# A change to a kernel

A Trainium2 kernel in raw Bass. Each change is traced through the code before it is run; then its result is given, and at the end why.

## The inputs

From the reference program:

~~~python
D_MODEL = 1024
BATCH = 1
SEQ = 1024
DEPTH = 2
DEC_BATCH = 1
DEC_SEQ = 32
PAST_LEN = 128
CHUNK = 64
N_MIXERS = 2
N_LAYERS_A = (DEPTH + 1) // 2
N_LAYERS_B = DEPTH // 2
A_HEADS = 16
A_HEAD_DIM = D_MODEL // A_HEADS
A_KV_HEADS = 4
A_GROUP = A_HEADS // A_KV_HEADS
IDX_HEADS = 8
IDX_DIM = 64
TOPK_MAX = 256
A_QBLOCK = CHUNK
A_Q_COLS = A_HEADS * A_HEAD_DIM
A_KV_COLS = A_KV_HEADS * A_HEAD_DIM
IDX_Q_COLS = IDX_HEADS * IDX_DIM
A_SPLITS = (A_Q_COLS, A_Q_COLS + A_KV_COLS, A_Q_COLS + 2 * A_KV_COLS,
            A_Q_COLS + 2 * A_KV_COLS + IDX_Q_COLS, A_Q_COLS + 2 * A_KV_COLS + IDX_Q_COLS + IDX_DIM)
A_IN_COLS = A_SPLITS[-1] + IDX_HEADS
IDX_SCALE = IDX_DIM ** -0.5 * IDX_HEADS ** -0.5
B_HEADS = 8
B_HEAD_DIM = D_MODEL // (2 * B_HEADS)
B_QBLOCK = 128
B_IN_COLS = 3 * B_HEADS * 2 * B_HEAD_DIM
D_FF = -(-8 * D_MODEL // (3 * 256)) * 256
PLE_DIM = 256
ALPHA = (2 * DEPTH) ** 0.25
BETA = (8 * DEPTH) ** -0.25
LN_EPS = 1e-5
_drawn_inputs = setup_inputs
def setup_inputs(seed: int = 0) -> dict:
    key = jax.random.key(seed)
    ks = jax.random.split(key, 24)
    n = jax.random.normal
    f32 = jnp.float32
    return {
        'x_prompt': n(ks[0], (BATCH, SEQ, D_MODEL), f32),
        'x_sample': n(ks[1], (DEC_BATCH, DEC_SEQ, D_MODEL), f32),
        'cache_a_k': n(ks[2], (N_LAYERS_A, DEC_BATCH, PAST_LEN, A_KV_HEADS, A_HEAD_DIM), f32),
        'cache_a_v': n(ks[3], (N_LAYERS_A, DEC_BATCH, PAST_LEN, A_KV_HEADS, A_HEAD_DIM), f32),
        'cache_a_kidx': n(ks[4], (N_LAYERS_A, DEC_BATCH, PAST_LEN, IDX_DIM), f32),
        'cache_b_k': n(ks[5], (N_LAYERS_B, DEC_BATCH, PAST_LEN, B_HEADS, 2 * B_HEAD_DIM), f32),
        'cache_b_v': n(ks[6], (N_LAYERS_B, DEC_BATCH, PAST_LEN, B_HEADS, 2 * B_HEAD_DIM), f32),
        'p_prompt': n(ks[7], (DEPTH, BATCH, SEQ, PLE_DIM), f32),
        'p_sample': n(ks[8], (DEPTH, DEC_BATCH, DEC_SEQ, PLE_DIM), f32),
        'a_w_in': n(ks[9], (N_LAYERS_A, D_MODEL, A_IN_COLS), f32) * D_MODEL ** -0.5,
        'a_w_out': n(ks[10], (N_LAYERS_A, A_Q_COLS, D_MODEL), f32) * (A_Q_COLS ** -0.5 * BETA),
        'b_w_in': n(ks[11], (N_LAYERS_B, D_MODEL, B_IN_COLS), f32) * D_MODEL ** -0.5,
        'b_lambda': n(ks[12], (N_LAYERS_B, 4, B_HEAD_DIM), f32) * 0.1,
        'b_subln': 1.0 + 0.02 * n(ks[13], (N_LAYERS_B, 2 * B_HEAD_DIM), f32),
        'b_w_out': n(ks[14], (N_LAYERS_B, 2 * B_HEADS * B_HEAD_DIM, D_MODEL), f32) * ((2 * B_HEADS * B_HEAD_DIM) ** -0.5 * BETA),
        'ffn_w13': n(ks[15], (DEPTH, D_MODEL, 2 * D_FF), f32) * D_MODEL ** -0.5,
        'ffn_w2': n(ks[16], (DEPTH, D_FF, D_MODEL), f32) * (D_FF ** -0.5 * BETA),
        'ple_w_proj': n(ks[17], (DEPTH, PLE_DIM, D_MODEL), f32) * (PLE_DIM ** -0.5 * BETA),
        'ple_w_gate': n(ks[18], (DEPTH, D_MODEL, D_MODEL), f32) * D_MODEL ** -0.5,
        'ln_gain': 1.0 + 0.02 * n(ks[19], (DEPTH, 2, D_MODEL), f32),
        'ln_bias': 0.02 * n(ks[20], (DEPTH, 2, D_MODEL), f32),
    }
def setup_inputs(seed=0):
    import zlib
    import numpy as np
    out = dict(_drawn_inputs(seed))
    spreads = {}
    factors = {}
    for name, (base, spread) in spreads.items():
        noise = np.random.default_rng([zlib.crc32(name.encode()), seed]).standard_normal(out[name].shape)
        drawn = base * np.exp(spread * noise) if base else spread * noise
        out[name] = __import__('jax').numpy.asarray(drawn.astype(out[name].dtype))
    for name, factor in factors.items():
        out[name] = (out[name] * factor).astype(out[name].dtype)
    return out
~~~

## The kernel

This version passes the check below. Parts that the changes do not touch are left out, as marked.

~~~python
import math
from contextlib import ExitStack
import concourse.bass as bass
from concourse import mybir
ALU = mybir.AluOpType
ACT = mybir.ActivationFunctionType
F32 = mybir.dt.float32
F32R = mybir.dt.float32r
BF16, I16, I32 = mybir.dt.bfloat16, mybir.dt.int16, mybir.dt.int32
P = 128
D = 1024
KC = D // P
# ... lines 13 to 18 stand in the diff
CHUNK = 64
KV = 4
IDXH, IDXD = 8, 64
TOPK, TOPK_SAMPLE = 256, (PAST + NEW) // 4
BH = 8
DFF = 2816
PLE = 256
DEPTH = 2
LIMIT = 99
ALPHA = (2 * DEPTH) ** 0.25
EPS = 1e-5
BIG = 1.0e30
BARRED = -3.0e38
TAKEN = -3.3e38
TAKEN_BELOW = -3.2e38
LOWEST = -3.4e38
TINY = 2.0 ** -126
SAMPLE_OUT = 81024
IDX_SCALE = IDXD ** -0.5 * IDXH ** -0.5
LAMBDA_INIT = 0.8 - 0.6 * math.exp(-0.3)
A_IN = 2120
QI0, KI0 = 1536, 2048
KEYCOLS = TOK + PAST
VBLK = QT + 2
# ... lines 43 to 47 left out
def logit_parts(tile):
    if tile == SAMPLE:
        return [(0, P, TOK), (P, NEW, SEQ)]
    L = keys_of(tile)
    return [(a, max(256, min(512, L - a)), a) for a in range(0, L, 512)]
def first_query(tile):
    return P * tile if tile < QT else TOK - P
class Core:
    pass
def ring_plan():
    phases = [("index", 1, [0, 1, 0, 1, 0]), ("attnA", 6, [0, 1]), ("outA", 1, [0, 1]),
# ... lines 59 to 61 left out
    base, plan = [0] * 4, {}
    for name, passes, slots in phases:
        plan[name] = (tuple(base), slots)
        for s in range(4):
            base[s] += passes * slots.count(s)
    return plan
PLAN = ring_plan()
def turn(phase, i, u):
    base, slots = PLAN[phase]
    s = slots[u]
    return s, i * slots.count(s) + (base[s] + slots[:u].count(s))
def load_unit(c, sp, phase, i, u, parts, kc):
    s, n = turn(phase, i, u)
    sp.wait_ge(c.split[s], 2 * n + 2)
    for dst, src in parts:
        sp.dma_start(dst(c.w_raw[s][:, 0:kc]), src).then_inc(c.loaded[s], 32 // len(parts))
def whole(t):
    return t
def split_unit(c, pool, phase, i, u, kc):
    s, n = turn(phase, i, u)
    pool.wait_ge(c.loaded[s], 32 * n + 32)
    pool.wait_ge(c.used[s], n + 1)
    nc = c.nc
    zero = c.zeros[:, :].rearrange("p (a b) -> p a b", a=1).to_broadcast([P, kc, P])
    nc.gpsimd.tensor_tensor(c.w_hi[s][:, 0:kc], c.w_raw[s][:, 0:kc], zero, ALU.add).then_inc(c.split[s], 1)
    pool.wait_ge(c.split[s], 2 * n + 3)
    nc.gpsimd.tensor_tensor(c.w_lo[s][:, 0:kc], c.w_raw[s][:, 0:kc], c.w_hi[s][:, 0:kc].bitcast(F32),
                            ALU.subtract).then_inc(c.split[s], 1)
def unit_ready(c, pe, phase, i, u):
    s, n = turn(phase, i, u)
    pe.wait_ge(c.split[s], 2 * n + 4)
    return s
def piece_done(c, mm, t, sem, s):
    mm.then_inc(sem, 1) if t < PIECES - 1 else mm.then_inc(c.used[s], 1)
def await_piece(c, eng, phase, i, u, t, sem, before):
    if t < PIECES - 1:
        eng.wait_ge(sem, 2 * before + t + 1)
    else:
        s, n = turn(phase, i, u)
        eng.wait_ge(c.used[s], n + 2)
def product(c, out, terms):
    last, n = None, 0
    for (wh, wl), (xh, xl) in terms:
        for w, x in ((wh, xh), (wh, xl), (wl, xh)):
            last = c.nc.tensor.matmul(out, w, x, start=(n == 0), stop=(n == 3 * len(terms) - 1))
            n += 1
    return last
def unit_product(c, out, s, kc, xh, xl, t, cols=P):
    return product(c, out, [((c.w_hi[s][:, k, 0:cols], c.w_lo[s][:, k, 0:cols]),
                             (xh[:, k, piece(t)], xl[:, k, piece(t)])) for k in range(kc)])
def piece(t):
# ... lines 113 to 227 stand in the diff
    kw_nat = c.at("kiw_nat", [P, 9, 72], F32, base + 21632)
# ... lines 229 to 265 stand in the diff
            mm = nc.tensor.transpose(bank(c, b)[0:n, 72 * at:72 * at + 72], kw[:, q:q + n], c.ident[0:72, 0:72])
# ... lines 267 to 284 stand in the diff
                nc.vector.tensor_copy(ki[64 * m:64 * m + 64, piece(t)], kw[0:64, piece(t)]).then_inc(s_k, 1)
        v.wait_ge(s_nt, 3)
        nc.vector.tensor_copy(kw_nat[:, 0:7, :], bank(c, 6, 504).rearrange("p (t n) -> p t n", n=72)).then_inc(s_nat, 1)
        nc.vector.tensor_copy(kw_nat[:, 7, :], bank(c, 7, 72)).then_inc(s_nat, 1)
        nc.vector.tensor_copy(kw_nat[0:NEW, 8, :], c.psum[0:NEW, 512 * 7 + 72:512 * 7 + 144]).then_inc(s_nat, 1)
        v.wait_ge(s_nat, 3)
# ... lines 291 to 296 stand in the diff
    nc = c.nc
    name = "attnA"
    no = c.phase_no
    keys = c.at("keysA", [P, 2, KEYCOLS], F32, A_BLOCKS["keys"])
    vals = c.at("valsA", [P, VBLK, KV, 65], F32, A_BLOCKS["vals"])
    v_col = c.at("v_colA", [P, TOK], F32, A_BLOCKS["v_col"])
    kc_nat = c.at("k_cacheA", [P, 256], F32, A_BLOCKS["v_col"] + 4 * 800)
    o_nat = c.at("o_natA", [P, 2, 2, 2, 64], F32, A_BLOCKS["v_col"])
    k_rows = c.at("k_rowsA", [P, 2, 4, P], F32, A_BLOCKS["rows"])
    tie = c.at("tieA", [P, SEQ], BF16, A_BLOCKS["rows"])
    rank = c.at("rankA", [P, SEQ], I16, A_BLOCKS["rows"] + 2048)
    small = A_BLOCKS["small"]
    def column(nm, dt=F32, n=6):
        nonlocal small
        t = c.at(nm + "A", [P, n], dt, small)
        small += 32
        return t
    count, bound, wanted, sign = column("count"), column("bound"), column("wanted"), column("sign")
    level, missed, level_bits = column("level"), column("missed"), column("level_bits", I32)
    above, top8, lowest, inverse = column("above"), column("top8", n=8), column("lowest", n=6), column("inverse", n=8)
    bits = level[:, :].bitcast(I32)
    assert small <= A_BLOCKS["shared"]
    sh = A_BLOCKS["shared"]
    relu = [c.at(f"relu{j}", [P, SEQ], F32, sh + 24480 + 4096 * j) for j in (0, 1)]
    junk = {t: c.at(f"junk{t}", [P, keys_of(t)], BF16, sh + 2048 * (t - 2)) for t in range(2, QT)}
    prob = c.at("probA", [P, 3, 2, SEQ], F32, sh)
    pt = c.at("ptA", [P, 4, 4, P], F32, sh + 24576)
    queries = c.o_col
    S = lambda n: c.sem(n + "A")
    s_dot, s_relu, s_acc, s_top = c.sem("dots"), c.sem("relu_done"), c.sem("scores_added"), c.sem("top_steps")
# ... lines 327 to 332 left out
    w = c.dram["a_w_in"][0].rearrange("(k p) n -> p k n", p=P)
# ... lines 334 to 338 left out
    subs = [(n, t, part) for n in range(12) for t in range(PIECES) for part in range(3)]
# ... lines 340 to 348 left out
        at = P * (QT - 1 - t) if t < QT else SEQ - 2 * P
# ... lines 350 to 377 left out
    def sync(sp):
        def weights(n):
            kind, x = UNITS[n]
            if kind == "Q":
                c2, h = x // 4, x % 4
                at = 512 * c2 + 64 * h
                parts = [(lambda t: t[:, :, 0:64], w[:, :, at:at + 64]),
                         (lambda t: t[:, :, 64:128], w[:, :, at + 256:at + 320])]
            else:
                at = (1024 if kind == "K" else 1280) + P * x
                parts = [(whole, w[:, :, at:at + P])]
            load_unit(c, sp, name, *unit(n), parts, KC)
        def k_out(x, r):
            k = 3 * x + r
            sp.wait_ge(s_rows, row_order.index((x, r)) + 1)
# ... lines 393 to 401 left out
        sp.wait_ge(c.phase_over, 3 * no)
        sp.dma_start(kc_nat[:, :], c.dram["cache_a_k"][0, 0].rearrange("s h d -> s (h d)")).then_inc(s_cache, 16)
        sp.dma_start(vals[:, VCACHE, :, 0:64], c.dram["cache_a_v"][0, 0]).then_inc(s_cache, 16)
# ... lines 405 to 413 left out
        for kv in range(KV):
            sp.dma_start(c.dram["new_a_v_prompt"][0, 0].rearrange("(t p) h d -> p t h d", p=P)[:, :, kv, :],
                         vals[:, 0:QT, kv, 0:64]).then_inc(s_vout, 16)
        sp.dma_start(c.dram["new_a_v_sample"][0, 0], vals[0:NEW, VNEW, :, 0:64]).then_inc(s_vout, 16)
# ... lines 418 to 420 left out
    def pool(g):
        for n in range(12):
            split_unit(c, g, name, *unit(n), KC)
    def tensor(pe):
# ... lines 425 to 437 left out
        def project(n, t, part):
            s = unit_ready(c, pe, name, *unit(n))
            q = 3 * n + t
            if part == 0 and q >= 3:
                pe.wait_ge(s_drained, q - 2)
            o = bank(c, 4 + q % 3, TP)
            terms = [(x, y, k) for k in range(KC) for x, y in ((c.w_hi, c.x_hi), (c.w_hi, c.x_lo), (c.w_lo, c.x_hi))]
            for j in range(8 * part, 8 * part + 8):
                x, y, k = terms[j]
                mm = nc.tensor.matmul(o, x[s][:, k, :], y[:, k, piece(t)], start=(j == 0), stop=(j == 23))
            if part == 2:
                piece_done(c, mm, t, s_piece, s)
            if (n, t, part) in ROWS_AFTER:
                turn_rows(*ROWS_AFTER[(n, t, part)])
        def turn_rows(n, r):
# ... lines 453 to 458 left out
            for j, t in enumerate(row_tiles(r)):
                cols = height(t)
                src = keys[:, x, P * t:P * t + cols] if kind == "K" else v_col[:, P * t:P * t + cols]
# ... lines 462 to 538 left out
    def scalar(act):
        def drain(n, t):
            kind, x = UNITS[n]
            q = 3 * n + t
            await_piece(c, act, name, *unit(n), t, s_piece, n)
            src = bank(c, 4 + q % 3, TP)
            if kind == "K":
                ins = nc.scalar.activation(keys[:, x, piece(t)], src, ACT.Copy)
            elif kind == "V":
                ins = nc.scalar.activation(v_col[:, piece(t)], src, ACT.Copy)
            else:
                c2, h = x // 4, x % 4
                ins = nc.scalar.activation(queries[:, 4 * c2 + 2 * (h % 2) + h // 2, piece(t)], src, ACT.Copy,
                                           scale=c.q_scale[:, x:x + 1])
            ins.then_inc(s_drained, 1)
        def rows(n, r):
            kind, x = UNITS[n]
            if kind == "K":
                return
            k = row_order.index((n, r))
            act.wait_ge(s_rt, k + 1)
            b = bank(c, 7)
            if r < 2:
                ins = nc.scalar.activation(vals[:, 4 * r:4 * r + 4, 2 * x:2 * x + 2, 0:64],
                                           b.rearrange("p (t h d) -> p t h d", t=4, h=2), ACT.Copy)
            else:
                ins = nc.scalar.activation(vals[0:NEW, VNEW, 2 * x:2 * x + 2, 0:64],
                                           b[0:NEW, 0:P].rearrange("p (h d) -> p h d", h=2), ACT.Copy)
            ins.then_inc(s_rows, 1)
# ... lines 568 to 590 left out
        def take_output(grp):
# ... lines 592 to 595 left out
            src = bank(c, 6 + grp % 2, 2 * P).rearrange("p (m q) -> p m q", m=2)[:, :, 0:n]
# ... lines 597 to 859 left out
def attention_b(c):
    nc = c.nc
    at = 0
# ... lines 863 to 872 left out
    vals = place("vals", [P, 2, VBLK, P], F32)
# ... lines 874 to 876 left out
    dist = place("dist", [P, SEQ + PAST + NEW], F32)
# ... lines 878 to 881 left out
    S = lambda n: c.sem(n + "B")
    s_piece, s_col, s_hi, s_drained = S("pieces"), S("columns_copied"), S("pieces_hi"), S("pieces_read")
# ... lines 884 to 893 left out
    V, K, Q = 0, 1, 2
# ... lines 895 to 919 left out
    def sync(sp):
        def weights(h, u):
            at = ((2 * D, D, 0)[u]) + P * h
            load_unit(c, sp, name, *unit(h, u), [(whole, w[:, :, at:at + P])], KC)
# ... lines 924 to 947 left out
    def pool(g):
        split_unit(c, g, name, 0, 0, KC)
        split_unit(c, g, name, 0, 1, KC)
        g.wait_ge(c.phase_over, 3 * no)
        nc.gpsimd.iota(dist[:, 0:SEQ], pattern=[[-1, SEQ]], base=SEQ - P, channel_multiplier=1,
                       allow_small_or_imprecise_dtypes=True).then_inc(s_iota, 1)
        nc.gpsimd.iota(dist[:, SEQ:], pattern=[[-1, PAST + NEW]], base=NEW, channel_multiplier=1,
                       allow_small_or_imprecise_dtypes=True).then_inc(s_iota, 1)
        for h in range(BH):
            for u in (V, K, Q):
                if (h, u) not in ((0, V), (0, K)):
                    split_unit(c, g, name, *unit(h, u), KC)
    def tensor(pe):
# ... lines 961 to 965 left out
        def project(h, u, t):
            s = unit_ready(c, pe, name, *unit(h, u))
            n = 3 * u + t
            b = piece_bank(h, u, t)
            before = [x for x in range(n) if piece_bank(h, x // 3, x % 3) == b]
            if before:
                bank_read(h, before[-1])
            elif h >= 1:
                bank_read(h - 1, 8)
            last = unit_product(c, bank(c, b, TP), s, KC, c.x_hi, c.x_lo, t)
            piece_done(c, last, t, s_piece, s)
# ... lines 977 to 1048 left out
    def scalar(act):
        def project(h, u, t):
            i, v = unit(h, u)
            await_piece(c, act, name, i, v, t, s_piece, 3 * h + u)
            src = bank(c, piece_bank(h, u, t), TP)
            if u == V:
                nc.scalar.activation(col[:, piece(t)], src, ACT.Copy).then_inc(s_col, 1)
            elif u == K:
                nc.scalar.activation(k_hi[:, h % 2, piece(t)], src, ACT.Copy).then_inc(s_hi, 1)
                nc.scalar.activation(col[:, piece(t)], src, ACT.Copy).then_inc(s_col, 1)
            else:
                nc.scalar.activation(q_hi[:, piece(t)], src, ACT.Copy, scale=-0.125 / slope(h)).then_inc(s_hi, 1)
        def rows(h, r):
            if r > 2:
                return
            act.wait_ge(s_rt, 6 * h + r + 1)
            b = bank(c, ROWS)
            if r == 0 and h >= 2:
                act.wait_ge(s_vout, 32 * (h - 1))
            if r < 2:
                nc.scalar.activation(vals[:, h % 2, 4 * r:4 * r + 4, :], b.rearrange("p (t d) -> p t d", t=4),
                                     ACT.Copy).then_inc(s_rows, 1)
            else:
                nc.scalar.activation(vals[0:NEW, h % 2, VNEW, :], b[0:NEW, 0:P], ACT.Copy).then_inc(s_rows, 1)
# ... lines 1073 to 1095 left out
        def take_output(g):
# ... lines 1097 to 1099 left out
            src = bank(c, 4)[P - n:P, 0:P]
# ... lines 1101 to 1118 left out
    def vector(v):
        def project(h, u, t):
            if u == V:
                return
            v.wait_ge(s_hi, 6 * h + 3 * (u - 1) + t + 1)
            src = bank(c, piece_bank(h, u, t), TP)
            if u == K:
                v.wait_ge(s_col, 6 * h + 3 + t + 1)
                nc.vector.tensor_tensor(k_lo[:, h % 2, piece(t)], src, k_hi[:, h % 2, piece(t)].bitcast(F32),
                                        ALU.subtract).then_inc(s_drained, 1)
            else:
                nc.vector.scalar_tensor_tensor(out=q_lo[:, piece(t)], in0=src, scalar=-0.125 / slope(h),
                                               in1=q_hi[:, piece(t)].bitcast(F32), op0=ALU.mult,
                                               op1=ALU.subtract).then_inc(s_drained, 1)
# ... lines 1133 to 1193 left out
def out_norm(c, kind):
    nc = c.nc
    A = kind == "A"
# ... lines 1197 to 1208 left out
    S = lambda n: c.shared_sem("out_" + n)
# ... lines 1210 to 1220 left out
    par = lambda kd, k: c.params[:, 32 * kd + 16 * layer + k:32 * kd + 16 * layer + k + 1]
    ORDER = (0, 1, 3, 2, 4, 5, 6, 7)
    def rows(t):
        return P if t < QT else NEW
    def tokens(t):
        return slice(P * t, P * t + rows(t))
# ... lines 1227 to 1232 left out
    def sync(sp):
# ... lines 1234 to 1246 left out
        for t in range(T):
# ... lines 1248 to 1251 left out
            if A:
                src = c.x_rows[P * t:P * t + P, :] if t < QT else c.dram["x_sample"][0]
            else:
                src = resid[tokens(t), :]
# ... lines 1256 to 1445 left out
def norm_tokens(c, layer):
# ... lines 1447 to 1455 left out
    S = lambda n: c.shared_sem("norm_" + n)
    s_par, s_t, s_st, s_mv, s_sd, s_co, s_n = (S(x) for x in ("gain_loaded", "y_turned", "y_stats", "y_moments", "y_root",
                                                              "y_coef", "y_normal"))
    s_g, s_x, s_bt, s_hi, s_lo = (S(x) for x in ("y_gained", "x_rows_done", "x_turned", "x_hi_new", "x_lo_new"))
    s_out = [S(f"x_rows_stored{j}") for j in range(3)]
    b_par, b_t, b_st, b_mv, b_sd, b_co, b_n, b_g, b_x, b_out = (layer * n for n in (32, T, 2 * T, T, T, 2 * T, T, T, T, 48))
    def rows(t):
        return P if t < QT else NEW
    def tokens(t):
        return slice(P * t, P * t + rows(t))
    def sync(sp):
        sp.dma_start(gain[:, :], c.dram["ln_gain"][layer, 1:2, :].to_broadcast([P, D])).then_inc(s_par, 16)
        sp.dma_start(shift[:, :], c.dram["ln_bias"][layer, 1:2, :].to_broadcast([P, D])).then_inc(s_par, 16)
        for t in range(T):
            sp.wait_ge(s_x, b_x + t + 1)
            if last_one:
                dst = c.dram["y_prompt"][0, tokens(t), :] if t < QT else c.dram["y_sample"][0]
            else:
                dst = c.x1[tokens(t), :]
            sp.dma_start(dst, xt[t % 3][0:rows(t), :]).then_inc(s_out[t % 3], 16)
        for j in range(3):
            sp.wait_ge(s_out[j], b_out + 48)
    def pool(g):
        g.wait_ge(s_par, b_par + 32)
        for t in range(T):
            n = rows(t)
            x = xt[t % 3][0:n, :]
            if last_one:
                g.wait_ge(s_g, b_g + t + 1)
            else:
                g.wait_ge(s_n, b_n + t + 1)
                nc.gpsimd.tensor_tensor(x, x, gain[0:n, :], ALU.mult).then_inc(s_g, 1)
                g.wait_ge(s_g, b_g + t + 1)
            nc.gpsimd.tensor_tensor(x, x, shift[0:n, :], ALU.add).then_inc(s_x, 1)
# ... lines 1490 to 1535 left out
    def vector(v):
# ... lines 1537 to 1550 left out
        for t in range(T + 2):
            if t < T:
# ... lines 1553 to 1563 left out
                nc.vector.scalar_tensor_tensor(out=coef[0:n, j, 2:3], in0=mv[0:n, j, 0:1], scalar=-1.0,
                                               in1=coef[0:n, j, 1:2], op0=ALU.mult, op1=ALU.mult).then_inc(s_co, 1)
# ... lines 1566 to 1573 left out
def ffn(c, layer):
# ... lines 1575 to 1580 left out
    S = lambda n: c.shared_sem("ffn_" + n)
    s_pn, s_pt, s_ph, s_pl = S("p_loaded"), S("p_transposed"), S("p_hi_done"), S("p_lo_done")
    s_gp, s_sg, s_pp, s_t, s_acc = S("gate_pieces"), S("gate_done"), S("ple_pieces"), S("gated"), S("ple_added")
# ... lines 1584 to 1596 left out
    def sync(sp):
        sp.wait_ge(c.phase_over, 3 * no)
        sp.dma_start(p_nat[:, 0:QT, :], c.dram["p_prompt"][layer, 0].rearrange("(t p) n -> p t n", p=P)).then_inc(s_pn, 16)
        sp.dma_start(p_nat[0:NEW, QT, :], c.dram["p_sample"][layer, 0]).then_inc(s_pn, 16)
# ... lines 1601 to 1611 left out
    def pool(g):
        with g.Fori(0, KC // 2) as i:
            for j in (0, 1):
                split_unit(c, g, ple, i, 2 * j, KC)
                split_unit(c, g, ple, i, 2 * j + 1, 2)
        with g.Fori(0, PAIRS) as i:
            for u in range(6):
                split_unit(c, g, fn, i, u, KC)
    def tensor(pe):
# ... lines 1621 to 1632 left out
        with pe.Fori(0, KC // 2) as i:
            for j in (0, 1):
                s = unit_ready(c, pe, ple, i, 2 * j)
                for t in range(PIECES):
                    pe.wait_ge(s_sg, b_sg + 6 * i + 3 * j + t + 1)
                    last = unit_product(c, bank(c, t, TP), s, KC, c.x_hi, c.x_lo, t)
                    piece_done(c, last, t, s_gp, s)
                s = unit_ready(c, pe, ple, i, 2 * j + 1)
                for t in range(PIECES):
                    pe.wait_ge(s_t, b_t + 6 * i + 3 * j + t + 1)
                    last = unit_product(c, bank(c, 3 + t, TP), s, 2, p_hi, p_lo, t)
                    piece_done(c, last, t, s_pp, s)
        pe.wait_ge(s_t, b_t + 3 * KC + 3)
        with pe.Fori(0, PAIRS) as i:
            for j in (0, 1):
                s = unit_ready(c, pe, fn, i, 2 * j)
                for t in range(PIECES):
# ... lines 1650 to 1652 left out
                    last = unit_product(c, bank(c, t, TP), s, KC, c.x_hi, c.x_lo, t)
                    piece_done(c, last, t, s_g, s)
                s = unit_ready(c, pe, fn, i, 2 * j + 1)
                for t in range(PIECES):
# ... lines 1657 to 1659 left out
                    last = unit_product(c, bank(c, 3 + t, TP), s, KC, c.x_hi, c.x_lo, t)
# ... lines 1661 to 1663 left out
            for t in range(PIECES):
                pe.wait_ge(s_hl, b_hl + 6 * i + 3 + t + 1 + 3)
                for m in range(KC):
# ... lines 1667 to 1675 left out
                    for j in (0, 1):
# ... lines 1677 to 1680 left out
                        if at_end:
                            mm.then_inc(c.used[s], 1)
                    if not at_end:
                        mm.then_inc(s_d, 1)
    def scalar(act):
        for k in (0, 1):
            for b in (0, 1):
                act.wait_ge(s_pt, b_pt + 2 * k + b + 1)
                nc.scalar.activation(p_hi[:, k, 512 * b:512 * b + 512], bank(c, 2 * k + b), ACT.Copy).then_inc(s_ph, 1)
        act.wait_ge(s_pt, b_pt + 5)
        nc.scalar.activation(p_hi[:, :, SEQ:TOK], bank(c, 4, 2 * NEW).rearrange("p (k t) -> p k t", k=2), ACT.Copy).then_inc(s_ph, 1)
        act.sem_inc(s_sg, 3)
        act.sem_inc(s_si, 3)
        with act.Fori(0, KC // 2) as i:
            for j in (0, 1):
                for t in range(PIECES):
                    await_piece(c, act, ple, i, 2 * j, t, s_gp, b_gp // 2 + 2 * i + j)
                    act.wait_ge(s_acc, b_acc + 6 * i + 3 * j + t + 1)
                    nc.scalar.activation(gate[:, 0, piece(t)], bank(c, t, TP), ACT.Sigmoid).then_inc(s_sg, 1)
        act.wait_ge(s_acc, b_acc + 3 * KC + 3)
        with act.Fori(0, PAIRS) as i:
            for j in (0, 1):
                for t in range(PIECES):
                    n = 6 * i + 3 * j + t
                    await_piece(c, act, fn, i, 2 * j, t, s_g, b_g // 2 + 2 * i + j)
                    act.wait_ge(s_hl, b_hl + n + 1)
                    nc.scalar.activation(gate[:, 0, piece(t)], bank(c, t, TP), ACT.Silu).then_inc(s_si, 1)
                for t in range(PIECES):
                    act.wait_ge(s_h, b_h + 6 * i + 3 * j + t + 1 + 3)
                    nc.scalar.activation(h_hi[:, j, piece(t)], gate[:, 1, piece(t)], ACT.Copy).then_inc(s_hh, 1)
    def vector(v):
        for k in (0, 1):
            for b in (0, 1):
                v.wait_ge(s_ph, b_ph + 2 * k + b + 1)
                nc.vector.tensor_tensor(p_lo[:, k, 512 * b:512 * b + 512], bank(c, 2 * k + b),
                                        p_hi[:, k, 512 * b:512 * b + 512].bitcast(F32), ALU.subtract).then_inc(s_pl, 1)
        v.wait_ge(s_ph, b_ph + 5)
        nc.vector.tensor_tensor(p_lo[:, :, SEQ:TOK], bank(c, 4, 2 * NEW).rearrange("p (k t) -> p k t", k=2),
                                p_hi[:, :, SEQ:TOK].bitcast(F32), ALU.subtract).then_inc(s_pl, 1)
        v.sem_inc(s_t, 3)
        v.sem_inc(s_acc, 3)
        v.sem_inc(s_h, 3)
        v.sem_inc(s_hl, 3)
        v.sem_inc(s_da, 24)
        with v.Fori(0, KC // 2) as i:
            for j in (0, 1):
                for t in range(PIECES):
                    n = 6 * i + 3 * j + t
                    await_piece(c, v, ple, i, 2 * j + 1, t, s_pp, b_pp // 2 + 2 * i + j)
                    v.wait_ge(s_sg, b_sg + n + 1 + 3)
                    g = gate[:, 0, piece(t)]
                    nc.vector.tensor_tensor(g, bank(c, 3 + t, TP), g, ALU.mult).then_inc(s_t, 1)
                    v.wait_ge(s_t, b_t + n + 1 + 3)
                    o = c.o_col[:, bass.ds(2 * i + j, 1), piece(t)]
                    nc.vector.scalar_tensor_tensor(out=o, in0=c.x_lo[:, bass.ds(2 * i + j, 1), piece(t)].bitcast(F32),
                                                   scalar=ALPHA, in1=g.rearrange("p (a t) -> p a t", a=1),
                                                   op0=ALU.mult, op1=ALU.add).then_inc(s_start, 1)
                    v.wait_ge(s_start, b_start + n + 1)
                    nc.vector.scalar_tensor_tensor(out=o, in0=c.x_hi[:, bass.ds(2 * i + j, 1), piece(t)].bitcast(F32),
                                                   scalar=ALPHA, in1=o, op0=ALU.mult, op1=ALU.add).then_inc(s_acc, 1)
        with v.Fori(0, PAIRS) as i:
            for j in (0, 1):
                for t in range(PIECES):
                    n = 6 * i + 3 * j + t
                    await_piece(c, v, fn, i, 2 * j + 1, t, s_u, b_u // 2 + 2 * i + j)
                    v.wait_ge(s_si, b_si + n + 1 + 3)
                    v.wait_ge(s_hl, b_hl + n + 1)
                    nc.vector.tensor_tensor(gate[:, 1, piece(t)], bank(c, 3 + t, TP), gate[:, 0, piece(t)],
                                            ALU.mult).then_inc(s_h, 1)
                    for done in ((), (0,), (1, 2))[t]:
                        v.wait_ge(s_hh, b_hh + 6 * i + 3 * j + done + 1)
                        nc.vector.tensor_tensor(h_lo[:, j, piece(done)], gate[:, 1, piece(done)],
                                                h_hi[:, j, piece(done)].bitcast(F32), ALU.subtract).then_inc(s_hl, 1)
            for t in range(PIECES):
                for m in range(KC):
                    if KC * t + m < 3 * KC - 1:
                        v.wait_ge(s_d, b_d + (3 * KC - 1) * i + KC * t + m + 1)
                    else:
                        s_, n_ = turn(fn, i, 5)
                        v.wait_ge(c.used[s_], n_ + 2)
                    o = c.o_col[:, m, piece(t)]
                    nc.vector.tensor_tensor(o, bank(c, (6 + m) % 8, TP), o, ALU.add).then_inc(s_da, 1)
# ... lines 1763 to 1767 left out
OUTS = [('y_prompt', (1, SEQ, D)), ('y_sample', (1, NEW, D)),
        ('new_a_k_prompt', (1, 1, SEQ, KV, 64)), ('new_a_v_prompt', (1, 1, SEQ, KV, 64)),
        ('new_a_kidx_prompt', (1, 1, SEQ, IDXD)),
        ('new_b_k_prompt', (1, 1, SEQ, BH, P)), ('new_b_v_prompt', (1, 1, SEQ, BH, P)),
# ... lines 1772 to 1774 left out
def program(nc, drams):
    with ExitStack() as ctx:
        c = Core()
        c.nc = nc
        c.dram = drams
        c.sem = lambda n: ctx.enter_context(nc.semaphore(n))
        shared = {}
        def shared_sem(n):
            if n not in shared:
                shared[n] = c.sem(n)
            return shared[n]
        c.shared_sem = shared_sem
        def sb(n, shape, dt=F32):
            return ctx.enter_context(nc.sbuf_tensor(n, shape, dt))
        c.x_rows = c.dram["x_prompt"].rearrange("b t d -> (b t) d")
        c.psum = ctx.enter_context(nc.psum_tensor("psum", [P, 8 * 512], F32))
        c.x_hi, c.x_lo = sb("x_hi", [P, KC, TOK], F32R), sb("x_lo", [P, KC, TOK], F32R)
        c.o_col = sb("o_col", [P, KC, TOK])
# ... lines 1793 to 1795 left out
        c.zeros, c.ident = sb("zeros", [P, 1]), sb("ident", [P, P])
        c.o_ms = sb("o_ms", [P, QT + 1, BH])
        c.q_scale = sb("q_scale", [P, 8])
        c.eps, c.neg_lam, c.rms_gain = sb("eps", [P, 1]), sb("neg_lam", [P, 1]), sb("rms_gain", [P, 1])
        c.params, c.idx_w = sb("params", [P, 66]), sb("idx_w", [P, 9, 8])
        c.end = nc.sbuf_usable_end
        c.base = (nc.sbuf_base + 63) // 64 * 64
        arena = sb("arena", [P, (c.end - c.base) // 4 - 16])
        c.at = lambda n, shape, dt, off: nc.alloc_sbuf_tensor_at(n, shape, dt, offset=c.base + off)
        bias_cols = bias_at(QT) + PAST + NEW
        c.bias_bytes = 4 * bias_cols
        for s in (0, 1):
            c.w_raw.append(c.at(f"w_raw{s + 2}", [P, KC, P], F32, 51456 + 4096 * s))
            c.w_hi.append(c.at(f"w_hi{s + 2}", [P, KC, P], F32R, 59648 + 4096 * s))
            c.w_lo.append(c.at(f"w_lo{s + 2}", [P, KC, P], F32R, 67840 + 4096 * s))
        c.bias = c.at("bias", [P, bias_cols], F32, 0)
        c.dist = c.at("dist", [P, SEQ], F32, (c.end - c.base - 4096) // 64 * 64)
        c.loaded, c.split, c.used = ([c.sem(f"{n}{s}") for s in range(4)] for n in ("w_loaded", "w_split", "w_used"))
        c.phase_over = c.sem("phase_over")
        c.phase_no = 0
        c.x1 = nc.dram_tensor("x1_rows", [TOK, D], F32, kind="Internal").ap()
        rows_flat = c.o_col[:, :, :].rearrange("p k t -> p (k t)")
# ... lines 1818 to 1824 stand in the diff
            c.phases.append(make(c, *args))
        def compute(eng, which):
            for n, phase in enumerate(c.phases):
                if phase[which]:
                    phase[which](eng)
                eng.drain().then_inc(c.phase_over, 1)
                eng.wait_ge(c.phase_over, 3 * n + 3)
                for also in phase[5:]:
                    also(eng)
        block = ctx.enter_context(nc.Block())
        @block.sync
        def _(sp):
            for phase in c.phases:
                if phase[0]:
                    phase[0](sp)
        @block.gpsimd
        def _(pool):
            for phase in c.phases:
                if phase[1]:
# ... lines 1844 to 1869 left out
~~~

## The check

Each version is built for the chip and then run in the instruction-level simulator with its race detector on. The run must end, and the outputs must be finite and agree with the reference within bounds. A version can fail by a data race, a semaphore race, a deadlock, NaN or inf, wrong values, a read of memory that it has not written, or a refusal by the build. The simulator fills memory that was never written with NaN and refuses most reads of bytes that still belong to an earlier tile.

## Change 1, to the kernel above

~~~diff
--- before.py
+++ after.py
@@ -13,6 +13,7 @@
 SEQ, NEW, PAST = 1024, 32, 128
 TOK = SEQ + NEW
 PIECES = 3
+SLOTS = 4
 TP = TOK // PIECES
 QT = SEQ // P
 SAMPLE = QT
@@ -113,115 +114,14 @@
     return slice(TP * t, TP * t + TP)
 def bank(c, b, n=512):
     return c.psum[:, 512 * b:512 * b + n]
-def load_x(c):
+A_BLOCKS = {"keys": 19072, "vals": 28544, "v_col": 38944, "rows": 43168, "small": 47264, "shared": 47776}
+def load_index(c):
     nc = c.nc
-    nat = c.at("x_nat", [P, 2, D], F32, 0)
-    par = c.at("ln_rows", [66, P], F32, 8192)
-    lam = c.at("lam_rows", [P, 4 * 64], F32, 8704)
-    lamp = c.at("lam_prod", [P, 64], F32, 9728)
-    lsum = c.at("lam_sum", [P, 4], F32, 9984)
-    s_nat = [c.sem("x_loaded0"), c.sem("x_loaded1")]
-    s_tail, s_par = c.sem("x_sample_loaded"), c.sem("params_loaded")
-    s_t, s_hi, s_lo = c.sem("x_transposed"), c.sem("x_hi_done"), c.sem("x_lo_done")
-    s_c, s_l = c.sem("const_steps"), c.sem("lambda_steps")
-    x = c.dram["x_prompt"].rearrange("b (t p) d -> (b t) p d", p=P)
-    def sync(sp):
-        sp.dma_start(nat[:, 0], x[0]).then_inc(s_nat[0], 16)
-        sp.dma_start(nat[:, 1], x[1]).then_inc(s_nat[1], 16)
-        sp.dma_start(par[0:32, :], c.dram["ln_gain"].rearrange("l w (k p) -> (l w k) p", p=P)).then_inc(s_par, 16)
-        sp.dma_start(par[32:64, :], c.dram["ln_bias"].rearrange("l w (k p) -> (l w k) p", p=P)).then_inc(s_par, 16)
-        sp.dma_start(par[64:65, :], c.dram["b_subln"]).then_inc(s_par, 16)
-        sp.dma_start(par[65:66, :], c.dram["b_subln"]).then_inc(s_par, 16)
-        sp.dma_start(lam[:, :], c.dram["b_lambda"].rearrange("l a d -> l (a d)").to_broadcast([P, 256])).then_inc(s_par, 16)
-        with sp.Fori(0, 3) as i:
-            for j in (0, 1):
-                sp.wait_ge(s_t, 4 * i + 2 * j + 6)
-                sp.dma_start(nat[:, j], c.x_rows[bass.ds(2 * P * i + P * (2 + j), P), :]).then_inc(s_nat[j], 16)
-        sp.wait_ge(s_t, 4 + 4 * 3 + 2)
-        sp.dma_start(nat[0:NEW, 0], c.dram["x_sample"].rearrange("b t d -> (b t) d")).then_inc(s_tail, 16)
-    def pool(g):
-        nc.gpsimd.memset(c.zeros[:, :], 0.0).then_inc(s_c, 1)
-        nc.gpsimd.memset(c.ident[:, :], 0.0).then_inc(s_c, 1)
-        nc.gpsimd.memset(c.eps[:, :], EPS).then_inc(s_c, 1)
-        g.wait_ge(s_c, 3)
-        nc.gpsimd.affine_select(out=c.ident[:, :], in_=c.ident[:, :], compare_op=ALU.not_equal, fill=1.0,
-                                base=0, pattern=[[-1, P]], channel_multiplier=1).then_inc(s_c, 1)
-        nc.gpsimd.iota(c.dist[:, :], pattern=[[-1, SEQ]], base=SEQ - P, channel_multiplier=1,
-                       allow_small_or_imprecise_dtypes=True).then_inc(s_c, 1)
-        for s in range(4):
-            g.sem_inc(c.split[s], 2)
-    def tensor(pe):
-        for s in range(4):
-            pe.sem_inc(c.used[s], 1)
-        pe.sem_inc(s_t, 4)
-        pe.wait_ge(s_c, 4)
-        with pe.Fori(0, 4) as i:
-            for j in (0, 1):
-                pe.wait_ge(s_nat[j], 16 * i + 16)
-                for b in (0, 1):
-                    pe.wait_ge(s_lo, 4 * i + 2 * j + b + 1)
-                    for k in range(4):
-                        mm = nc.tensor.transpose(bank(c, 2 * j + b)[:, P * k:P * k + P],
-                                                 nat[:, j, P * (4 * b + k):P * (4 * b + k) + P], c.ident[:, :])
-                    mm.then_inc(s_t, 1)
-        pe.wait_ge(s_tail, 16)
-        for k in range(KC):
-            mm = nc.tensor.transpose(bank(c, 4)[:, NEW * k:NEW * k + NEW], nat[0:NEW, 0, P * k:P * k + P],
-                                     c.ident[0:NEW, 0:NEW])
-        mm.then_inc(s_t, 1)
-        pe.wait_ge(s_par, 80)
-        nc.tensor.transpose(bank(c, 5)[:, 0:66], par[:, :], c.ident[0:66, 0:66]).then_inc(s_t, 1)
-    def places(i, j):
-        for b in (0, 1):
-            yield 2 * j + b, (slice(4 * b, 4 * b + 4), bass.ds(2 * P * i + P * j, P)), b
-    def scalar(act):
-        with act.Fori(0, 4) as i:
-            for j in (0, 1):
-                for bk, (ks, ts), b in places(i, j):
-                    act.wait_ge(s_t, 4 * i + 2 * j + b + 5)
-                    nc.scalar.activation(c.x_hi[:, ks, ts], bank(c, bk).rearrange("p (k t) -> p k t", k=4),
-                                         ACT.Copy).then_inc(s_hi, 1)
-        act.wait_ge(s_t, 21)
-        nc.scalar.activation(c.x_hi[:, :, SEQ:TOK], bank(c, 4, KC * NEW).rearrange("p (k t) -> p k t", k=KC),
-                             ACT.Copy).then_inc(s_hi, 1)
-        act.wait_ge(s_l, 2)
-        nc.scalar.activation(lsum[:, 2:4], lsum[:, 0:2], ACT.Exp).then_inc(s_l, 1)
-    def vector(v):
-        v.sem_inc(s_lo, 4)
-        for x in range(8):
-            for m in (0, 1):
-                head = 4 * (2 * (x // 4) + m) + x % 4
-                nc.vector.memset(c.q_scale[64 * m:64 * m + 64, x:x + 1], -0.125 * 2.0 ** ((head + 1) / 2))
-        with v.Fori(0, 4) as i:
-            for j in (0, 1):
-                for bk, (ks, ts), b in places(i, j):
-                    v.wait_ge(s_hi, 4 * i + 2 * j + b + 1)
-                    nc.vector.tensor_tensor(c.x_lo[:, ks, ts], bank(c, bk).rearrange("p (k t) -> p k t", k=4),
-                                            c.x_hi[:, ks, ts].bitcast(F32), ALU.subtract).then_inc(s_lo, 1)
-        v.wait_ge(s_hi, 17)
-        nc.vector.tensor_tensor(c.x_lo[:, :, SEQ:TOK], bank(c, 4, KC * NEW).rearrange("p (k t) -> p k t", k=KC),
-                                c.x_hi[:, :, SEQ:TOK].bitcast(F32), ALU.subtract).then_inc(s_lo, 1)
-        v.wait_ge(s_t, 22)
-        nc.vector.tensor_copy(c.params[:, :], bank(c, 5, 66)).then_inc(s_lo, 1)
-        v.wait_ge(s_lo, 22)
-        nc.vector.tensor_scalar(c.rms_gain[:, :], c.params[:, 64:65], 1.0 - LAMBDA_INIT, None,
-                                ALU.mult).then_inc(s_lo, 1)
-        v.wait_ge(s_c, 5)
-        nc.vector.scalar_tensor_tensor(out=c.dist[:, :], in0=c.dist[:, :], scalar=-1.0, in1=c.dist[:, :],
-                                       op0=ALU.mult, op1=ALU.max).then_inc(s_lo, 1)
-        v.wait_ge(s_par, 80)
-        for m in (0, 1):
-            nc.vector.tensor_tensor_reduce(lamp[:, :], lam[:, P * m:P * m + 64], lam[:, P * m + 64:P * m + P],
-                                           1.0, 0.0, ALU.mult, ALU.add, lsum[:, m:m + 1]).then_inc(s_l, 1)
-            v.wait_ge(s_l, m + 1)
-        v.wait_ge(s_l, 3)
-        nc.vector.tensor_tensor(c.neg_lam[:, :], lsum[:, 3:4], lsum[:, 2:3], ALU.subtract).then_inc(s_l, 1)
-        v.wait_ge(s_l, 4)
-        nc.vector.tensor_scalar(c.neg_lam[:, :], c.neg_lam[:, :], -LAMBDA_INIT, None, ALU.add).then_inc(s_l, 1)
-    return sync, pool, tensor, scalar, vector
-A_BLOCKS = {"keys": 19072, "vals": 28544, "v_col": 38944, "rows": 43168, "small": 47264, "shared": 47776}
-def index_projection(c):
-    nc = c.nc
+    nat = c.at("x_nat", [P, QT + 1, D], F32, 0)
+    par = c.at("ln_rows", [66, P], F32, 36864)
+    lam = c.at("lam_rows", [P, 4 * 64], F32, 37376)
+    lamp = c.at("lam_prod", [P, 64], F32, 38400)
+    lsum = c.at("lam_sum", [P, 4], F32, 38656)
     base = A_BLOCKS["shared"]
     qi = c.at("qi", [P, 4, TOK], F32, base)
     ki = c.at("ki", [P, KEYCOLS], F32, base + 16896)
@@ -229,37 +129,109 @@
     cache = c.at("kidx_cache", [P, IDXD], F32, base + 24224)
     kw = c.at("kiw", [72, TOK], F32, A_BLOCKS["v_col"])
     c.qi, c.ki = qi, ki
+    s_x = [c.sem(f"x_loaded{j}") for j in range(4)]
+    s_par = c.sem("params_loaded")
+    s_t, s_hi, s_lo = c.sem("x_transposed"), c.sem("x_hi_done"), c.sem("x_lo_done")
+    s_c, s_l = c.sem("const_steps"), c.sem("lambda_steps")
     s_p, s_q, s_k = c.sem("idx_pieces"), c.sem("idx_queries_copied"), c.sem("idx_keys_copied")
     s_kw, s_nt, s_nat = c.sem("kiw_copied"), c.sem("kiw_transposed"), c.sem("kiw_nat_done")
     s_ca, s_out = c.sem("kidx_cache_loaded"), c.sem("kidx_stored")
     w = c.dram["a_w_in"][0].rearrange("(k p) n -> p k n", p=P)
+    GROUP = (0, 1, 1, 2, 2, 2, 3, 3, 3)
+    RING = (4, 5, 6, 7)
+    def rows(t):
+        return P if t < QT else NEW
+    def tokens(t):
+        return slice(P * t, P * t + rows(t))
+    def half_bank(t, b):
+        n = rows(t)
+        return bank(c, RING[(2 * t + b) % 4], 4 * n).rearrange("p (k t) -> p k t", k=4)
     def sync(sp):
-        for u in range(4):
-            load_unit(c, sp, "index", 0, u, [(whole, w[:, :, QI0 + P * u:QI0 + P * u + P])], KC)
-        load_unit(c, sp, "index", 0, 4, [(lambda t: t[:, :, 0:72], w[:, :, KI0:KI0 + 72])], KC)
-        sp.wait_ge(c.phase_over, 3)
+        def x_tile(t):
+            src = c.x_rows[tokens(t), :] if t < QT else c.dram["x_sample"][0]
+            sp.dma_start(nat[0:rows(t), t], src).then_inc(s_x[GROUP[t]], 16)
+        def weights(u):
+            if u < 4:
+                load_unit(c, sp, "index", 0, u, [(whole, w[:, :, QI0 + P * u:QI0 + P * u + P])], KC)
+            else:
+                load_unit(c, sp, "index", 0, 4, [(lambda t: t[:, :, 0:72], w[:, :, KI0:KI0 + 72])], KC)
+        x_tile(0)
+        x_tile(1)
+        x_tile(2)
+        weights(0)
+        for t in (3, 4, 5):
+            x_tile(t)
+        weights(1)
+        for t in (6, 7, 8):
+            x_tile(t)
+        sp.dma_start(par[0:32, :], c.dram["ln_gain"].rearrange("l w (k p) -> (l w k) p", p=P)).then_inc(s_par, 16)
+        sp.dma_start(par[32:64, :], c.dram["ln_bias"].rearrange("l w (k p) -> (l w k) p", p=P)).then_inc(s_par, 16)
+        sp.dma_start(par[64:65, :], c.dram["b_subln"]).then_inc(s_par, 16)
+        sp.dma_start(par[65:66, :], c.dram["b_subln"]).then_inc(s_par, 16)
+        sp.dma_start(lam[:, :], c.dram["b_lambda"].rearrange("l a d -> l (a d)").to_broadcast([P, 256])).then_inc(s_par, 16)
         sp.dma_start(cache[:, :], c.dram["cache_a_kidx"][0, 0]).then_inc(s_ca, 16)
+        for u in (2, 3, 4):
+            weights(u)
         sp.wait_ge(s_nat, 3)
         sp.dma_start(c.dram["new_a_kidx_prompt"][0, 0].rearrange("(t p) d -> p t d", p=P),
                      kw_nat[:, 0:QT, 0:IDXD]).then_inc(s_out, 16)
         sp.dma_start(c.dram["new_a_kidx_sample"][0, 0], kw_nat[0:NEW, QT, 0:IDXD]).then_inc(s_out, 16)
     def pool(g):
+        nc.gpsimd.memset(c.zeros[:, :], 0.0).then_inc(s_c, 1)
+        nc.gpsimd.memset(c.ident[:, :], 0.0).then_inc(s_c, 1)
+        nc.gpsimd.memset(c.eps[:, :], EPS).then_inc(s_c, 1)
+        for s in range(SLOTS):
+            g.sem_inc(c.split[s], 2)
+        g.wait_ge(s_c, 3)
+        nc.gpsimd.affine_select(out=c.ident[:, :], in_=c.ident[:, :], compare_op=ALU.not_equal, fill=1.0,
+                                base=0, pattern=[[-1, P]], channel_multiplier=1).then_inc(s_c, 1)
+        nc.gpsimd.iota(c.dist[:, :], pattern=[[-1, SEQ]], base=SEQ - P, channel_multiplier=1,
+                       allow_small_or_imprecise_dtypes=True).then_inc(s_c, 1)
         for u in range(5):
             split_unit(c, g, "index", 0, u, KC)
     def tensor(pe):
-        for u in range(5):
+        def turn_x(t):
+            n = rows(t)
+            pe.wait_ge(s_x[GROUP[t]], 16 * GROUP.count(GROUP[t]))
+            for b in (0, 1):
+                if t >= 2:
+                    pe.wait_ge(s_lo, 2 * t + b - 3)
+                for k in range(4):
+                    mm = nc.tensor.transpose(half_bank(t, b)[:, k], nat[0:n, t, P * (4 * b + k):P * (4 * b + k) + P],
+                                             c.ident[0:n, 0:n])
+                mm.then_inc(s_t, 1)
+        def project(u, t):
             s = unit_ready(c, pe, "index", 0, u)
+            if u == 0:
+                pe.wait_ge(s_lo, (6, 12, 18)[t])
+            elif u >= 2:
+                pe.wait_ge(s_q, 3 * (u - 2) + t + 1)
+            b = 3 * (u % 2) + t
+            last = unit_product(c, bank(c, b, TP) if u < 4 else c.psum[0:72, 512 * b:512 * b + TP], s, KC,
+                                c.x_hi, c.x_lo, t, P if u < 4 else 72)
+            piece_done(c, last, t, s_p, s)
+        for s in range(SLOTS):
+            pe.sem_inc(c.used[s], 1)
+        pe.wait_ge(s_c, 4)
+        for t in range(4):
+            turn_x(t)
+        project(0, 0)
+        turn_x(4)
+        turn_x(5)
+        project(0, 1)
+        for t in (6, 7, 8):
+            turn_x(t)
+        project(0, 2)
+        for u in range(1, 5):
             for t in range(PIECES):
-                b = 3 * (u % 2) + t
-                if u >= 2:
-                    pe.wait_ge(s_q, 3 * (u - 2) + t + 1)
-                last = unit_product(c, bank(c, b, TP) if u < 4 else c.psum[0:72, 512 * b:512 * b + TP], s, KC,
-                                    c.x_hi, c.x_lo, t, P if u < 4 else 72)
-                piece_done(c, last, t, s_p, s)
+                project(u, t)
+        pe.wait_ge(s_par, 80)
+        nc.tensor.transpose(bank(c, 6)[:, 0:66], par[:, :], c.ident[0:66, 0:66]).then_inc(s_t, 1)
         pe.wait_ge(s_ca, 16)
         pe.wait_ge(s_q, 12)
         nc.tensor.transpose(c.psum[0:64, 512 * 3:512 * 3 + P], cache[:, :], c.ident[:, :]).then_inc(s_nt, 1)
         pe.wait_ge(s_kw, 3)
+        pe.wait_ge(s_lo, 19)
         for t in range(9):
             b, at = (6, t) if t < 7 else (7, t - 7)
             q, n = P * t, P if t < QT else NEW
@@ -267,18 +239,55 @@
             if t in (6, 8):
                 mm.then_inc(s_nt, 1)
     def scalar(act):
-        for u in range(4):
+        def x_high(t):
+            for b in (0, 1):
+                act.wait_ge(s_t, 2 * t + b + 1)
+                nc.scalar.activation(c.x_hi[:, 4 * b:4 * b + 4, tokens(t)], half_bank(t, b), ACT.Copy).then_inc(s_hi, 1)
+        def drain(u, t):
+            await_piece(c, act, "index", 0, u, t, s_p, u)
+            if u < 4:
+                nc.scalar.activation(qi[:, u, piece(t)], bank(c, 3 * (u % 2) + t, TP), ACT.Copy).then_inc(s_q, 1)
+            else:
+                nc.scalar.activation(kw[:, piece(t)], c.psum[0:72, 512 * t:512 * t + TP], ACT.Copy).then_inc(s_kw, 1)
+        for t in range(6):
+            x_high(t)
+        drain(0, 0)
+        for t in (6, 7, 8):
+            x_high(t)
+        drain(0, 1)
+        drain(0, 2)
+        for u in range(1, 5):
             for t in range(PIECES):
-                await_piece(c, act, "index", 0, u, t, s_p, u)
-                nc.scalar.activation(qi[:, u, piece(t)], bank(c, 3 * (u % 2) + t, TP), ACT.Copy).then_inc(s_q, 1)
-        for t in range(PIECES):
-            await_piece(c, act, "index", 0, 4, t, s_p, 4)
-            nc.scalar.activation(kw[:, piece(t)], c.psum[0:72, 512 * t:512 * t + TP], ACT.Copy).then_inc(s_kw, 1)
+                drain(u, t)
         act.wait_ge(s_nt, 1)
         for m in (0, 1):
             nc.scalar.activation(ki[64 * m:64 * m + 64, TOK:KEYCOLS], c.psum[0:64, 512 * 3:512 * 3 + P],
                                  ACT.Copy).then_inc(s_k, 1)
+        act.wait_ge(s_l, 2)
+        nc.scalar.activation(lsum[:, 2:4], lsum[:, 0:2], ACT.Exp).then_inc(s_l, 1)
     def vector(v):
+        for x in range(8):
+            for m in (0, 1):
+                head = 4 * (2 * (x // 4) + m) + x % 4
+                nc.vector.memset(c.q_scale[64 * m:64 * m + 64, x:x + 1], -0.125 * 2.0 ** ((head + 1) / 2))
+        for t in range(9):
+            for b in (0, 1):
+                v.wait_ge(s_hi, 2 * t + b + 1)
+                nc.vector.tensor_tensor(c.x_lo[:, 4 * b:4 * b + 4, tokens(t)], half_bank(t, b),
+                                        c.x_hi[:, 4 * b:4 * b + 4, tokens(t)].bitcast(F32), ALU.subtract).then_inc(s_lo, 1)
+        v.wait_ge(s_c, 5)
+        nc.vector.scalar_tensor_tensor(out=c.dist[:, :], in0=c.dist[:, :], scalar=-1.0, in1=c.dist[:, :],
+                                       op0=ALU.mult, op1=ALU.max).then_inc(s_c, 1)
+        v.wait_ge(s_par, 80)
+        for m in (0, 1):
+            nc.vector.tensor_tensor_reduce(lamp[:, :], lam[:, P * m:P * m + 64], lam[:, P * m + 64:P * m + P],
+                                           1.0, 0.0, ALU.mult, ALU.add, lsum[:, m:m + 1]).then_inc(s_l, 1)
+            v.wait_ge(s_l, m + 1)
+        v.wait_ge(s_t, 19)
+        nc.vector.tensor_copy(c.params[:, :], bank(c, 6, 66)).then_inc(s_lo, 1)
+        v.wait_ge(s_lo, 19)
+        nc.vector.tensor_scalar(c.rms_gain[:, :], c.params[:, 64:65], 1.0 - LAMBDA_INIT, None,
+                                ALU.mult).then_inc(s_lo, 1)
         for t in range(PIECES):
             v.wait_ge(s_kw, t + 1)
             for m in (0, 1):
@@ -291,6 +300,10 @@
         nc.vector.tensor_scalar(c.idx_w[:, 0:QT, :], kw_nat[:, 0:QT, 64:72], IDX_SCALE, None, ALU.mult).then_inc(s_nat, 1)
         nc.vector.tensor_scalar(c.idx_w[0:NEW, QT, :], kw_nat[0:NEW, QT, 64:72], IDX_SCALE, None,
                                 ALU.mult).then_inc(s_nat, 1)
+        v.wait_ge(s_l, 3)
+        nc.vector.tensor_tensor(c.neg_lam[:, :], lsum[:, 3:4], lsum[:, 2:3], ALU.subtract).then_inc(s_l, 1)
+        v.wait_ge(s_l, 4)
+        nc.vector.tensor_scalar(c.neg_lam[:, :], c.neg_lam[:, :], -LAMBDA_INIT, None, ALU.add).then_inc(s_l, 1)
     c.kidx_stored = lambda eng: eng.wait_ge(s_out, 32)
     return sync, pool, tensor, scalar, vector, c.kidx_stored
 def mixer_a(c):
@@ -1818,7 +1831,7 @@
         o_sample = c.at("o_sample", [NEW, D], F32, SAMPLE_OUT)
         c.o_tok = lambda t: rows_flat[:, D * t:D * t + D] if t < QT else o_sample[:, :]
         c.phases = []
-        for make, *args in ((load_x,), (index_projection,), (mixer_a,), (out_norm, "A"),
+        for make, *args in ((load_index,), (mixer_a,), (out_norm, "A"),
                             (ffn, 0), (norm_tokens, 0), (attention_b,), (out_norm, "B"), (ffn, 1),
                             (norm_tokens, 1))[:LIMIT]:
             c.phase_no = len(c.phases)
~~~

### Trace

1. The diff, in order:
 - `SLOTS = 4` is added.
 - `load_x` and `index_projection` become `load_index`. `x_nat` grows to [P, 9, D] at offset 0, with `par`, `lam`, `lamp` and `lsum` behind it. New names are `s_x[0..3]`, `GROUP`, `RING = (4, 5, 6, 7)` and `half_bank`.
 - sync interleaves x tiles with weight units and drops `sp.wait_ge(c.phase_over, 3)`.
 - pool takes the constants and the `split` credits.
 - tensor gets `turn_x`, `project` and the params transpose in bank 6.
 - scalar gets `x_high`, `drain` and the late Exp.
 - vector gets `x_lo`, dist, lambda and params, with `neg_lam` last.
 - The phase list loses one entry.

2. Do the arena ranges overlap?
 - `x_nat` is 9 * 4096 = 36864 bytes. `par` ends at 37376, `lam` at 38400, `lamp` at 38656 and `lsum` at 38672.
 - `kw` starts at 38944 and ends at 43168.
 - From 47776: `qi` ends at 64672, `ki` at 69408, `kw_nat` at 72000 and `cache` at 72256.
 - Slots 2 and 3 (from 51456) alias `qi`, but the index ring is [0, 1, 0, 1, 0].
 - All live ranges are disjoint.

3. Who uses those bytes next? Mixer A's `keys` (19072) and `vals` (28544) lie over `x_nat`. The compute engines reach them after `eng.wait_ge(c.phase_over, 3 * n + 3)`. The sync DMA into `vals` follows `sp.wait_ge(c.phase_over, 3 * no)`, where `no` is now 1, so it waits for 3. Barrier numbers come from `c.phase_no` and `enumerate`, so they shift together on every printed line.

4. The removed wait of 3 protected the cache DMA from phase 0 bytes. Now `cache` at 72000 meets nothing of this phase, and this is the first phase. No earlier owner exists.

5. x loads. Group 0 holds tile 0 and is waited at 16. Group 1 holds tiles 1 and 2, waited at 32. Groups 2 and 3 hold three tiles each, waited at 48. Every wait is the full total, which the Trainium skill's DMA page requires for landed data. Tile 8 loads 32 rows and `nat[0:n, t, ...]` reads 32 with `ident[0:32, 0:32]`, so no unwritten row is read.

6. Bank reuse in the ring. Half h = 2t + b uses bank 4 + h % 4, and reusing it needs half h-4 read, that is `s_lo` >= h-3. The code waits for `2 * t + b - 3`, which is the same number.
 - t=2, b=0: wait 1, bank 4.
 - t=5, b=1: wait 8, bank 7.
 - t=8, b=1: wait 14, bank 5.
 - Vector waits for `s_hi` at `2 * t + b + 1` before its read, so `s_lo` also covers scalar's read, and the two engines never share a bank at once.

7. Are x_hi and x_lo complete for each piece? Pieces end at 352, 704 and 1056. Piece 0 needs tiles 0 to 2 (6 halves), piece 1 tiles 0 to 5 (12), piece 2 all nine (18). The tuple is (6, 12, 18). Tile 3 starts at column 384, outside piece 0, so its writes do not touch what project(0, 0) reads.

8. Projection banks. Even units use 0 to 2 and odd units 3 to 5. Unit 1 writes banks 4 and 5, which the ring used last for tile 8. It has no wait of its own; is that a bank conflict? project(0, 2) precedes it on the same sequencer with `s_lo` >= 18, so every ring bank is read by then. Unit 2, t=0 waits `s_q` 1; unit 4, t=2 waits `s_q` 9, the drain of unit 2's bank 2.

9. Can the interleaving deadlock?
 - PE: turns 0 to 3, project(0, 0), turns 4 and 5, project(0, 1), turns 6 to 8, project(0, 2).
 - Scalar: x_high 0 to 5, drain(0, 0), x_high 6 to 8, then drains 1 and 2.
 - project(0, 0) needs `s_lo` 6, which needs x_high 0 to 2 only. project(0, 1) needs 12, before any drain. Turn 8 needs 13 and 14, so x_high(6), behind drain(0, 0), already satisfied by `s_p` 1. project(0, 2) needs 18, before drain(0, 1).
 - Vector's first wait outside these tiles comes after its eighteenth increment. No cycle there.

10. Weight ring. Pool adds 2 to each `split`, so unit 0's load waits for 2. Unit 2 has s=0, n=1: sync waits `split[0]` 4, pool waits `loaded[0]` 64 and `used[0]` 2, PE waits `split[0]` 6. Unit 4 has n=2: 6, 96, 3 and 8. PE gives `used` its first 1 before anything else. Sync issues every x tile, parameter and cache load before unit 2's wait, so PE's first projection is not starved.

11. Constants. `zeros`, `ident` and `eps` bring `s_c` to 3, affine_select 4, iota 5. The split reads `zeros` behind `g.wait_ge(s_c, 3)`; PE waits 4 for `ident`. Vector now adds to the same semaphore. Could that meet a wait for pool's work? It follows `v.wait_ge(s_c, 5)`, and no wait exceeds 5, so that increment substitutes for none of them.

12. Lambda. The second reduce into `lamp` follows `s_l` 1. Scalar's Exp waits 2 and gives 3; vector waits 3, then 4 for the in-place add. Increments of two engines alternate behind waits. Exp sits behind `s_nt` 1, which depends on `s_par`, `s_ca` and `s_q` 12, none needing vector's tail.

13. The params transpose in bank 6. It follows all projections and `s_par` 80 (five DMAs of 16). Bank 6 was last read for tile 7, inside `s_lo` 18. `s_t` goes 18 to 19, vector waits 19, copies and makes `s_lo` 19. PE waits `s_lo` 19 before the kw transposes overwrite bank 6. `rms_gain` waits 19 and makes 20. Both waits need precisely the copy, the nineteenth increment.

14. Tail. The cache transpose enters bank 3 after `s_q` 12, past unit 3's drain of it. Kw transposes need `s_kw` 3. Vector's path to `s_nt` 3 runs through s_t 19, s_lo 19 and s_kw 3, all produced before PE needs anything further from vector than 19. The `kw_nat` readbacks follow `s_nt` 3. Sync stores after `s_nat` 3, and `kidx_stored` still guards later reuse.

15. Operand forms. GpSimd touches only SBUF. `half_bank` for tile 8 is [P, 4, 32], matching `tokens(8)` = 1024:1056. Transposes are fp32 into fp32 PSUM. Semaphores grow by one net: four `x_loaded` against two plus `x_sample_loaded`. The total cannot be formed from the printed lines.

16. Weighing. No printed line leaves an unordered access, unmet wait or unwritten byte. The riskiest new access is unit 1's matmul into ring banks 4 and 5, closed by `pe.wait_ge(s_lo, (6, 12, 18)[t])` at t=2; next is bank 6, closed by `pe.wait_ge(s_lo, 19)`. The remaining doubt lies in left-out lines that might depend on the phase count. The forecast is a pass.

Verdict before the run: it passes the check (chance of passing: 88 in 100).

### Result

The version passed the check. It also gave the right result on a Trainium2 chip.

## Why change 1 passed

A near version failed with a data race:

~~~text
PsumBankConflict: PSUM bank conflict (core 0): Activation READ(psum) and the earlier PE WRITE(psum) both use PSUM bank 3, partitions 0-31, and nothing orders them: the earlier instruction is PE instruction #120 and engine Activation is only synchronized with PE instructions through #116.
Prior Instruction I-1586 :  PE Matmult out=[dt.float32@psum_set+1760:[[4096, 128], [1, 32]]] in=[dt.float32@ident_set:[[128, 32], [1, 32]], dt.float32@x_nat_58_set+9088:[[9216, 32], [1, 128]]] start_tensor_calc=True stop_tensor_calc=True is_transpose=True tile_size=(32, 128) tile_position=(0, 0)  update:S[x_transposed]++1
[cut]
~~~

From that version to this one:

~~~diff
--- before.py
+++ after.py
@@ -146,7 +146,5 @@
     def half_bank(t, b):
         n = rows(t)
-        if t < QT:
-            return bank(c, RING[(2 * t + b) % 4]).rearrange("p (k t) -> p k t", k=4)
-        return bank(c, 3, KC * n).rearrange("p (k t) -> p k t", k=KC)[:, 4 * b:4 * b + 4]
+        return bank(c, RING[(2 * t + b) % 4], 4 * n).rearrange("p (k t) -> p k t", k=4)
     def sync(sp):
         def x_tile(t):
@@ -197,5 +195,5 @@
             pe.wait_ge(s_x[GROUP[t]], 16 * GROUP.count(GROUP[t]))
             for b in (0, 1):
-                if 2 <= t < QT:
+                if t >= 2:
                     pe.wait_ge(s_lo, 2 * t + b - 3)
                 for k in range(4):
~~~

The place that could most easily break is tile 8's pair of half-transposes. Scalar's `act.wait_ge(s_t, 2 * t + b + 1)` releases its read of the first half at 17, while PE may still be transposing the second.

The near version put both halves in bank 3 through `bank(c, 3, KC * n)`. Its message names PE #120, writing at 1760 = 1536 + 7 * 32, the last of tile 8's eight transposes. Activation was synchronized only through #116, four earlier: the end of the first half. The Activation instruction is not named; it is likely the `x_high(8)` read with b = 0.

Here `half_bank` uses `RING[(2 * t + b) % 4]` for every tile. Half 16 gets bank 4 and half 17 gets bank 5, so the overlap touches different banks. Returning to the ring makes the second differing line necessary: `if t >= 2:` applies `pe.wait_ge(s_lo, 2 * t + b - 3)`, 13 and 14 for tile 8. Those values prove that halves 12 and 13 have left banks 4 and 5. Vector's subtraction follows `s_hi`, so `s_lo` covers scalar's read too.

The rule is the Trainium skill's PSUM page: two engines must not access one bank and 32-partition quadrant at once, even at different columns. The message applies it to partitions 0-31.

The trace in hindsight. The forecast was right. Step 6 decided it: bank 4 + h % 4 with a wait for h-3, run to bank 5 and wait 14 at the last half. Its formula also separates the two halves of tile 8, though the step spells out only reuse four halves later, and step 16 ranked unit 1's matmul as the larger risk. One sentence is false: step 4 says that the removed wait protected the cache DMA from phase 0 bytes, but the old `load_x` buffers printed in the diff ended at offset 10000 and `cache` starts at 72000, so they shared none; its conclusion that the wait can go stands. The result supports the bank 6 handover of step 13 and the interleaving of step 9. Step 15 could not form the semaphore total and step 16 left unseen phase-count lines open; the build and the passing run settle both.

To carry over. When transposes are pipelined with per-half semaphore releases, check that the half being read and the half still being written lie in different PSUM banks, and that each reused bank waits for its last reader, including the short final tile.
